# A change to a kernel

A Trainium2 kernel in raw Bass for eight cores. Each change is traced through the code before it is run; then its result is given, and at the end why.

## The reference

~~~python
import math
import jax, jax.numpy as jnp
from jax import lax
import numpy as np
D_MODEL = 1024
BATCH = 16
SEQ = 4096
DEPTH = 2
ATTN_WIDTH = D_MODEL // 2
ATTN_HEAD_DIM = 64
N_ATTN_HEADS = ATTN_WIDTH // ATTN_HEAD_DIM
Q_BLOCK = 128
SSM_WIDTH = D_MODEL // 4
SSM_GROUP_CH = 16
SSM_GROUPS = SSM_WIDTH // SSM_GROUP_CH
SSM_STATE = 64
POOL_WIDTH = D_MODEL // 4
POOL_WINDOWS = (2, 4, 8, 16)
POOL_GROUPS = len(POOL_WINDOWS)
POOL_CH = POOL_WIDTH // POOL_GROUPS
N_BRANCHES = 3
D_FF = 4 * D_MODEL
NORM_EPS = 1e-6
IN_SPLITS = (ATTN_WIDTH, ATTN_WIDTH, ATTN_WIDTH, N_ATTN_HEADS, SSM_WIDTH, POOL_WIDTH, N_BRANCHES * D_MODEL)
IN_COLS = sum(IN_SPLITS)
IN_OFFSETS = tuple(int(o) for o in np.cumsum(IN_SPLITS)[:-1])
def _rms_norm(x, gain):
    xf = x.astype(jnp.float32)
    y = xf * lax.rsqrt(jnp.mean(xf * xf, axis=-1, keepdims=True) + NORM_EPS)
    return y * gain.astype(jnp.float32)
def _forgetting_attention(q, k, v, f_logit, q_gain, k_gain):
    b, s, h, dh = q.shape
    q = _rms_norm(q, q_gain) * (dh ** -0.5)
    k = _rms_norm(k, k_gain)
    v = v.astype(jnp.float32)
    cum = jnp.cumsum(jax.nn.log_sigmoid(f_logit.astype(jnp.float32)), axis=1)
    cum = cum.transpose(0, 2, 1)
    n_blk = s // Q_BLOCK
    q_blocks = q.reshape(b, n_blk, Q_BLOCK, h, dh).transpose(1, 0, 2, 3, 4)
    c_blocks = cum.reshape(b, h, n_blk, Q_BLOCK).transpose(2, 0, 1, 3)
    k_pos = jnp.arange(s)
    def one_block(args):
        blk, qb, cb = args
        q_pos = blk * Q_BLOCK + jnp.arange(Q_BLOCK)
        logits = jnp.einsum('bqhd,bkhd->bhqk', qb, k) + (cb[..., :, None] - cum[..., None, :])
        logits = jnp.where(k_pos[None, :] <= q_pos[:, None], logits, -jnp.inf)
        p = jax.nn.softmax(logits, axis=-1)
        return jnp.einsum('bhqk,bkhd->bqhd', p, v)
    out = lax.map(one_block, (jnp.arange(n_blk), q_blocks, c_blocks))
    return out.transpose(1, 0, 2, 3, 4).reshape(b, s, h * dh)
def _s5_mixer(u, a_re, a_im, log_dt, b_re, b_im, c_re, c_im, d, w_glu):
    bsz, s, _ = u.shape
    f32 = jnp.float32
    uf = u.astype(f32)
    ug = uf.reshape(bsz, s, SSM_GROUPS, SSM_GROUP_CH)
    a_re, a_im = a_re.astype(f32), a_im.astype(f32)
    b_re, b_im = b_re.astype(f32), b_im.astype(f32)
    c_re, c_im = c_re.astype(f32), c_im.astype(f32)
    dt = jnp.exp(log_dt.astype(f32))[:, None]
    mag = jnp.exp(a_re * dt)
    ab_re = mag * jnp.cos(a_im * dt)
    ab_im = mag * jnp.sin(a_im * dt)
    den = a_re * a_re + a_im * a_im
    nr, ni = ab_re - 1.0, ab_im
    coef_re = ((nr * a_re + ni * a_im) / den)[..., None]
    coef_im = ((ni * a_re - nr * a_im) / den)[..., None]
    bb_re = coef_re * b_re - coef_im * b_im
    bb_im = coef_re * b_im + coef_im * b_re
    bu_re = jnp.einsum('gnc,bsgc->bsgn', bb_re, ug)
    bu_im = jnp.einsum('gnc,bsgc->bsgn', bb_im, ug)
    a_seq_re = jnp.broadcast_to(ab_re, (1, s, SSM_GROUPS, SSM_STATE))
    a_seq_im = jnp.broadcast_to(ab_im, (1, s, SSM_GROUPS, SSM_STATE))
    def combine(e1, e2):
        a1r, a1i, b1r, b1i = e1
        a2r, a2i, b2r, b2i = e2
        return (a1r * a2r - a1i * a2i,
                a1r * a2i + a1i * a2r,
                a2r * b1r - a2i * b1i + b2r,
                a2r * b1i + a2i * b1r + b2i)
    _, _, x_re, x_im = lax.associative_scan(combine, (a_seq_re, a_seq_im, bu_re, bu_im), axis=1)
    y = jnp.einsum('gcn,bsgn->bsgc', c_re, x_re) - jnp.einsum('gcn,bsgn->bsgc', c_im, x_im)
    y = y.reshape(bsz, s, SSM_WIDTH) + d.astype(f32) * uf
    y = jax.nn.gelu(y)
    g_a, g_b = jnp.split(y @ w_glu.astype(f32), 2, axis=-1)
    return g_a * jax.nn.sigmoid(g_b)
def _multiscale_pool(p, pool_w, pool_scale):
    bsz, s, _ = p.shape
    pf = p.astype(jnp.float32)
    positions = jnp.arange(1, s + 1, dtype=jnp.float32)
    outs = []
    for g, w in enumerate(POOL_WINDOWS):
        pg = pf[..., g * POOL_CH:(g + 1) * POOL_CH]
        cs = jnp.cumsum(pg, axis=1)
        lagged = jnp.pad(cs, ((0, 0), (w, 0), (0, 0)))[:, :s]
        mean = (cs - lagged) / jnp.minimum(positions, w)[None, :, None]
        outs.append(mean - pg)
    pooled = jnp.stack(outs, axis=2)
    mixed = jnp.einsum('bsgc,gcd->bsgd', pooled, pool_w.astype(jnp.float32))
    return mixed.reshape(bsz, s, POOL_WIDTH) * pool_scale.astype(jnp.float32)
def setup_inputs(seed: int = 0) -> dict:
    key = jax.random.key(seed)
    ks = jax.random.split(key, 32)
    f32 = jnp.float32
    L = DEPTH
    nrm = lambda k, shape, scale: jax.random.normal(k, shape, f32) * scale
    a_im_base = math.pi * jnp.arange(SSM_STATE, dtype=f32)
    return {
        'x': nrm(ks[0], (BATCH, SEQ, D_MODEL), 1.0),
        'mix_norm': 1.0 + nrm(ks[1], (L, D_MODEL), 0.02),
        'w_in': nrm(ks[2], (L, D_MODEL, IN_COLS), D_MODEL ** -0.5),
        'b_forget': jax.random.uniform(ks[3], (L, N_ATTN_HEADS), f32, 1.0, 5.0),
        'q_norm': 1.0 + nrm(ks[4], (L, ATTN_HEAD_DIM), 0.02),
        'k_norm': 1.0 + nrm(ks[5], (L, ATTN_HEAD_DIM), 0.02),
        'ssm_a_re': -0.5 + nrm(ks[6], (L, SSM_GROUPS, SSM_STATE), 0.01),
        'ssm_a_im': a_im_base + nrm(ks[7], (L, SSM_GROUPS, SSM_STATE), 0.01),
        'ssm_log_dt': jax.random.uniform(ks[8], (L, SSM_GROUPS), f32, math.log(1e-3), math.log(1e-1)),
        'ssm_b_re': nrm(ks[9], (L, SSM_GROUPS, SSM_STATE, SSM_GROUP_CH), (2 * SSM_GROUP_CH) ** -0.5),
        'ssm_b_im': nrm(ks[10], (L, SSM_GROUPS, SSM_STATE, SSM_GROUP_CH), (2 * SSM_GROUP_CH) ** -0.5),
        'ssm_c_re': nrm(ks[11], (L, SSM_GROUPS, SSM_GROUP_CH, SSM_STATE), SSM_STATE ** -0.5),
        'ssm_c_im': nrm(ks[12], (L, SSM_GROUPS, SSM_GROUP_CH, SSM_STATE), SSM_STATE ** -0.5),
        'ssm_d': nrm(ks[13], (L, SSM_WIDTH), 1.0),
        'w_glu': nrm(ks[14], (L, SSM_WIDTH, 2 * SSM_WIDTH), SSM_WIDTH ** -0.5),
        'pool_w': nrm(ks[15], (L, POOL_GROUPS, POOL_CH, POOL_CH), POOL_CH ** -0.5),
        'pool_scale': 1.0 + nrm(ks[16], (L, POOL_WIDTH), 0.02),
        'w_br_attn': nrm(ks[17], (L, ATTN_WIDTH, D_MODEL), ATTN_WIDTH ** -0.5),
        'w_br_ssm': nrm(ks[18], (L, SSM_WIDTH, D_MODEL), SSM_WIDTH ** -0.5),
        'w_br_pool': nrm(ks[19], (L, POOL_WIDTH, D_MODEL), POOL_WIDTH ** -0.5),
        'b_gate': nrm(ks[20], (L, N_BRANCHES * D_MODEL), 0.01),
        'w_out': nrm(ks[21], (L, D_MODEL, D_MODEL), D_MODEL ** -0.5),
        'mlp_norm': 1.0 + nrm(ks[22], (L, D_MODEL), 0.02),
        'w_up': nrm(ks[23], (L, D_MODEL, D_FF), D_MODEL ** -0.5),
        'w_down': nrm(ks[24], (L, D_FF, D_MODEL), D_FF ** -0.5),
    }
def reference(x, mix_norm, w_in, b_forget, q_norm, k_norm, ssm_a_re, ssm_a_im, ssm_log_dt,
              ssm_b_re, ssm_b_im, ssm_c_re, ssm_c_im, ssm_d, w_glu, pool_w, pool_scale,
              w_br_attn, w_br_ssm, w_br_pool, b_gate, w_out, mlp_norm, w_up, w_down):
    bsz, s, _ = x.shape
    dt = x.dtype
    for l in range(DEPTH):
        h = _rms_norm(x, mix_norm[l]).astype(dt)
        z = h @ w_in[l]
        q, k, v, f_logit, u_ssm, u_pool, gate_logit = jnp.split(z, IN_OFFSETS, axis=-1)
        heads = (bsz, s, N_ATTN_HEADS, ATTN_HEAD_DIM)
        y_attn = _forgetting_attention(q.reshape(heads), k.reshape(heads), v.reshape(heads),
                                       f_logit + b_forget[l], q_norm[l], k_norm[l]).astype(dt)
        y_ssm = _s5_mixer(u_ssm, ssm_a_re[l], ssm_a_im[l], ssm_log_dt[l], ssm_b_re[l], ssm_b_im[l],
                          ssm_c_re[l], ssm_c_im[l], ssm_d[l], w_glu[l]).astype(dt)
        y_pool = _multiscale_pool(u_pool, pool_w[l], pool_scale[l]).astype(dt)
        gates = jax.nn.sigmoid(gate_logit.astype(jnp.float32) + b_gate[l].astype(jnp.float32))
        gates = gates.reshape(bsz, s, N_BRANCHES, D_MODEL)
        merged = (gates[:, :, 0] * (y_attn @ w_br_attn[l])
                  + gates[:, :, 1] * (y_ssm @ w_br_ssm[l])
                  + gates[:, :, 2] * (y_pool @ w_br_pool[l]))
        x = (x + merged.astype(dt) @ w_out[l]).astype(dt)
        h = _rms_norm(x, mlp_norm[l]).astype(dt)
        act = jnp.square(jax.nn.relu(h @ w_up[l]))
        x = (x + act @ w_down[l]).astype(dt)
    return x
~~~

## The kernel

This version passes the check below. Parts that the changes do not touch are left out, as marked.

~~~python
import contextlib
import math
import numpy as np
import concourse.bass as bass
import concourse.mybir as mybir
from concourse.bass_utils import run_bass_kernel_spmd
F32 = mybir.dt.float32
BF16 = mybir.dt.bfloat16
ALU = mybir.AluOpType
AF = mybir.ActivationFunctionType
AX = mybir.AxisListType
D = 1024
DEPTH = 2
DFF = 4096
NH = 8
DH = 64
INC = 5128
EPS = 1e-6
NCORES = 8
ENGS = ("pe", "act", "dve", "pool", "sp")
N_DMA_SEMS = 12
SAME_ENGINE_SYNC = True
class Buf:
    __slots__ = ("name", "w", "r")
    def __init__(self, name):
        self.name = name
        self.w = None
        self.r = {}
class Op:
    __slots__ = ("eng", "idx", "fn", "deps", "dma", "needs_inc", "sem", "semval")
    def __init__(self, eng, idx, fn, deps, dma):
        self.eng, self.idx, self.fn, self.deps, self.dma = eng, idx, fn, deps, dma
        self.needs_inc = False
        self.sem = None
        self.semval = None
class Sched:
    def __init__(self, nc, es, same_engine_sync=SAME_ENGINE_SYNC):
# ... lines 38 to 43 left out
        self.esem = {e: es.enter_context(nc.semaphore("es_" + e)) for e in ENGS if e != "sp"}
        self.dsem = {}
        for e in ("sp", "act", "pool"):
            for j in range(N_DMA_SEMS):
                self.dsem[(e, j)] = es.enter_context(nc.semaphore(f"ds_{e}_{j}"))
        self.total = {e: 0 for e in ENGS}
        self.nwaits = {e: 0 for e in ENGS}
    def buf(self, name):
        b = self.bufs.get(name)
        if b is None:
            b = self.bufs[name] = Buf(name)
        return b
    def _b(self, x):
        return x if isinstance(x, Buf) else self.buf(x)
    def op(self, eng, fn, reads=(), writes=(), dma=False):
        reads = [self._b(x) for x in reads]
        writes = [self._b(x) for x in writes]
        deps = {}
        for b in reads:
            if b.w is not None:
                deps[id(b.w)] = b.w
        for b in writes:
            if b.w is not None:
                deps[id(b.w)] = b.w
            for o in b.r.values():
                deps[id(o)] = o
        o = Op(eng, len(self.q[eng]), fn, list(deps.values()), dma)
        if dma:
            i = self.ndma[eng]
            self.ndma[eng] += 1
            o.sem = (eng, i % N_DMA_SEMS)
            o.semval = 16 * (i // N_DMA_SEMS + 1)
        self.q[eng].append(o)
        for b in reads:
            key = ("dma", eng, o.idx) if dma else eng
            b.r[key] = o
        for b in writes:
            b.w = o
            b.r = {}
        for d in o.deps:
            if not d.dma:
                d.needs_inc = True
        return o
    def dma(self, eng, out, in_, reads=(), writes=(), **kw):
        return self.op(eng, lambda e: e.dma_start(out=out, in_=in_, **kw), reads, writes, dma=True)
    def emit(self):
# ... lines 90 to 98 left out
        def replay(e, engobj):
            known = {}
            for o in self.q[e]:
# ... lines 102 to 109 left out
                if o.dma and o.semval > 16:
                    k = o.sem
                    waits[k] = max(waits.get(k, 0), o.semval - 16)
                for k, v in waits.items():
                    if known.get(k, 0) < v:
# ... lines 115 to 131 left out
            def _(e):
                replay("sp", e)
            @block.tensor
            def _(e):
                replay("pe", e)
            @block.scalar
            def _(e):
                replay("act", e)
            @block.vector
            def _(e):
                replay("dve", e)
            @block.gpsimd
            def _(e):
                replay("pool", e)
# ... lines 146 to 151 left out
SBUF_KB = 206
class View:
    def __init__(self, c, pfx, banks):
        self.c, self.base, self.pfx = c, c.s, pfx
        self.banks = {k: ["@b%d" % i for i in v] for k, v in banks.items()}
        self.last = {}
        self.snap = None
        self.special = {}
        self.seen = set()
        self.gen = []
        self.ivs = []
        c.views.append(self)
    def zone(self, off, end):
        pos = [int(off * 1024)]
        lim = int(end * 1024)
        def sb(name, shape, dtype, names=None):
            n = 1
            for d in shape[1:]:
                n *= d
            nb = n * (2 if dtype == BF16 else 4)
            nb = (nb + 31) // 32 * 32
            a = pos[0]
            pos[0] = a + nb
            assert pos[0] <= lim, (self.pfx, name, pos[0], lim)
            iv = (a, a + nb)
            self.ivs.append(iv)
            if names is None:
                self.gen.append(iv)
            else:
                for x in names:
                    self.special[x] = iv
            ap = self.c.arena[0:shape[0], a // 4:(a + nb) // 4]
            if dtype != F32:
                ap = ap.bitcast(dtype)
            ap = ap[:, 0:n]
            if len(shape) > 2:
                ks = ["a%d" % i for i in range(len(shape) - 1)]
                ap = ap.rearrange("p (" + " ".join(ks) + ") -> p " + " ".join(ks),
                                  **{k: d for k, d in zip(ks, shape[1:])})
            return ap
        return sb
    def resolve(self, names):
# ... lines 194 to 212 left out
        return out
    def op(self, eng, fn, reads=(), writes=(), dma=False):
        o = self.base.op(eng, fn, self.resolve(reads), self.resolve(writes), dma)
        self.last[("d",) + o.sem if dma else eng] = o
        return o
    def dma(self, eng, out, in_, reads=(), writes=(), **kw):
        return self.op(eng, lambda e: e.dma_start(out=out, in_=in_, **kw), reads, writes, dma=True)
class Ctx:
    def __init__(self, nc, es):
        self.nc = nc
        self.s = Sched(nc, es)
        self.views = []
        self.arena = es.enter_context(nc.sbuf_tensor("arena", [128, SBUF_KB * 256], F32))
        self.psum = es.enter_context(nc.psum_tensor("psum", [128, 4096], F32))
    def ps(self, bank, nb=1):
        return self.psum[:, 512 * bank:512 * (bank + nb)]
    def snapshot(self, ivs, me):
        m = {}
        for v in self.views:
            if v is me or not any(a < d and b > e for (a, d) in ivs for (e, b) in v.ivs):
                continue
            for k, o in v.last.items():
                if k not in m or m[k].idx < o.idx:
                    m[k] = o
        return m
def make_identity(s, ident, name="ident"):
    s.op("pool", lambda e: e.memset(ident[:], 1.0), writes=[name])
    s.op("pool", lambda e: e.affine_select(out=ident[:], in_=ident[:], pattern=[[-1, 128]],
                                           compare_op=ALU.is_equal, fill=0.0, base=0, channel_multiplier=1),
         reads=[name], writes=[name])
def load_w(s, l, dst, src, name, deps):
    if deps is None:
        s.dma("pool", dst, src, writes=[name])
    else:
        s.dma("sp", dst, src, reads=deps, writes=[name])
def phase_a(c, l, NSEQ, S, x_d, P, scr, xname):
    s = View(c, f"a{l}.", {"pA0": [0], "pA1": [1], "pA2": [2], "pA3": [3], "pN0": [4], "pN1": [5], "pP": [6],
                           "pC": [7]})
    TT = 512
    NTS = S // TT
    NT = NSEQ * NTS
    NA = 2056
# ... lines 255 to 260 left out
    R = z("R", [128, TT], F32, ["R"])
# ... lines 262 to 265 left out
    onesf = z("onesf", [128, 128], F32, ["onesf"])
    ident = z("ident", [128, 128], BF16, ["ident"])
    identf = z("identf", [128, 128], F32, ["identf"])
    blk = z("blk", [128, 128], BF16, ["blk"])
    mtmp = z("mtmp", [128, 128], F32, ["mtmp"])
    mrat = z("mrat", [128, 128], F32, ["mrat"])
    iot = z("iot", [128, 128], F32, ["iot"])
    z = s.zone(198, 206)
    h0 = z("h0", [128, 8, TT], BF16, ["hT0"])
    z = s.zone(134, 198)
    iot_i = z("iot_i", [128, 128], mybir.dt.int32)
    trone = z("trone", [128, 512], F32)
    MT = z("MT", [128, 12, 128], BF16)
    X = [X0, z("X1", [128, 8, TT], F32)]
    hT = [h0, z("hT1", [128, 8, TT], BF16)]
    sq = [z(f"sq{i}", [128, TT], BF16) for i in range(3)]
    lnq = [z("lnq", [128, TT], F32)]
    rq = [z(f"rq{i}", [128, TT], F32) for i in range(2)]
    qa = [z(f"qa{i}", [128, TT], BF16) for i in range(3)]
    vst = [z("vst", [128, 8, 4, 64], BF16)]
    UT = [z("UT", [128, 2, 8, 8, 8], F32)]
    ub = [z(f"ub{i}", [128, 4, 256], BF16) for i in range(2)]
    fl = [z(f"fl{i}", [128, 4, 8], F32) for i in range(2)]
    cc = [z(f"cc{i}", [8, TT], F32) for i in range(2)]
    r1 = acc[1][0:8]
    c3 = [z("c3", [8, 3, TT], BF16)]
# ... lines 292 to 294 left out
    pP = c.ps(6)
    pC = c.ps(7)
    mul, add, sub = ALU.mult, ALU.add, ALU.subtract
    def load(i):
        if i < NT:
            s.dma("sp", X[i % 2][:], x_d[:, i * TT:(i + 1) * TT].rearrange("(k p) t -> p k t", p=128),
                  reads=xname(i), writes=[f"X{i % 2}"])
# ... lines 302 to 317 left out
    for i, nm in ((0, "q_norm"), (1, "k_norm")):
        for hh in range(2):
            s.dma("act", qkg[64 * hh:64 * hh + 64, i:i + 1], P[nm][l].rearrange("(d o) -> d o", o=1),
                  writes=[f"qkg{i}{hh}"], allow_slow_non_contiguous=True)
    s.dma("act", bfg[:], P["b_forget"][l:l + 1, :].partition_broadcast(128), writes=["bfg"])
    s.op("dve", lambda e: e.memset(onesf[:], 1.0), writes=["onesf"])
    s.op("dve", lambda e: e.memset(blk[:], 0.0), writes=["blk"])
    for hh in range(2):
        s.op("dve", lambda e, hh=hh: e.memset(blk[64 * hh:64 * hh + 64, 64 * hh:64 * hh + 64], 1.0), writes=["blk"])
    TS(s, "dve", qkg[:, 0:1], qkg[:, 0:1], DH ** -0.5, mul, ["qkg00", "qkg01"], ["qkg0"])
    CP(s, "dve", qkg[:, 1:2], qkg[:, 1:2], ["qkg10", "qkg11"], ["qkg1"])
    def consts():
        make_identity(s, ident)
        CP(s, "dve", identf[:], ident[:], ["ident"], ["identf"])
        s.op("pool", lambda e: e.memset(trone[:], 1.0), writes=["trone"])
        s.op("pool", lambda e: e.affine_select(out=trone[:], in_=trone[:], pattern=[[1, 512]],
                                               compare_op=ALU.is_ge, fill=0.0, base=0, channel_multiplier=-1),
             reads=["trone"], writes=["trone"])
        s.op("pool", lambda e: e.iota(iot_i[:], pattern=[[1, 128]], base=0, channel_multiplier=0), writes=["iot_i"])
        CP(s, "dve", iot[:], iot_i[:], ["iot_i"], ["iot"])
    def make_mt():
        for g, w in enumerate(POOL_WINDOWS):
            s.op("pool", lambda e, w=w: e.memset(mtmp[:], 1.0 / w), reads=["mtmp", "mrat", "MT"], writes=["mtmp"])
            s.op("pool", lambda e: e.affine_select(out=mtmp[:], in_=mtmp[:], pattern=[[1, 128]], compare_op=ALU.is_ge,
                                                   fill=0.0, base=0, channel_multiplier=-1),
                 reads=["mtmp"], writes=["mtmp"])
            s.op("pool", lambda e, w=w: e.affine_select(out=mtmp[:], in_=mtmp[:], pattern=[[-1, 128]],
                                                        compare_op=ALU.is_ge, fill=0.0, base=w - 1,
                                                        channel_multiplier=1),
                 reads=["mtmp"], writes=["mtmp"])
            TT_(s, "pool", MT[:, g * 3 + 0, :], mtmp[:], identf[:], sub, ["mtmp", "identf"], ["MT"])
            TS(s, "dve", mrat[:], iot[:], 1.0, add, ["iot"], ["mrat"])
            s.op("dve", lambda e: e.reciprocal(out=mrat[:], in_=mrat[:]), reads=["mrat"], writes=["mrat"])
            TS(s, "dve", mrat[:], mrat[:], float(w), mul, ["mrat"], ["mrat"], scalar2=1.0, op1=ALU.max)
            TT_(s, "dve", mrat[:], mrat[:], mtmp[:], mul, ["mrat", "mtmp"], ["mrat"])
            TT_(s, "dve", MT[:, g * 3 + 2, :], mrat[:], identf[:], sub, ["mrat", "identf"], ["MT"])
            s.op("pool", lambda e, w=w: e.memset(mtmp[:], 1.0 / w), reads=["mtmp", "mrat", "MT"], writes=["mtmp"])
            s.op("pool", lambda e, w=w: e.affine_select(out=mtmp[:], in_=mtmp[:], pattern=[[-1, 128]],
                                                        compare_op=ALU.is_ge, fill=0.0, base=-(129 - w),
                                                        channel_multiplier=1),
                 reads=["mtmp"], writes=["mtmp"])
            CP(s, "pool", MT[:, g * 3 + 1, :], mtmp[:], ["mtmp"], ["MT"])
# ... lines 360 to 374 left out
        for _ in range(3):
# ... lines 376 to 395 left out
    def back(i):
        if i < 0 or i >= NT:
            return
        q_, tq = divmod(i, NTS)
        b = i % 2
        F, fn = fl[b], f"fl{b}"
        fv = F[:].rearrange("p a h -> p (a h)")
        ACTF(s, fv, fv, AF.Exp, [fn], [fn], scale=-1.0)
        ACTF(s, fv, fv, AF.Ln, [fn], [fn], scale=1.0, bias=1.0)
        yield
        yield
        for j in range(4):
            MM(s, pC[0:8, 128 * j:512], fv[:, 8 * j:8 * j + 8], trone[:, 0:512 - 128 * j], [fn, "trone"], ["pC"],
               start=(j == 0), stop=(j == 3))
        CC, cn = cc[b], f"cc{b}"
        C3, c3n = c3[0], "c3"
        if tq == 0:
            TS(s, "dve", CC[:], pC[0:8, :], -1.0, mul, ["pC"], [cn])
        else:
            TS(s, "dve", CC[:], pC[0:8, :], -1.0, mul, ["pC", f"cc{1 - b}"], [cn], scalar2=cc[1 - b][:, TT - 1:TT],
               op1=add)
        yield
        U, un = ub[b], f"ub{b}"
        UP, upn = ub[1 - b], f"ub{1 - b}"
        YP, yn = ypT[0], "ypT"
        for kc in range(2):
            for g in (2 * kc, 2 * kc + 1):
                po = 64 * (g % 2)
                for j in range(4):
                    o = pP[po:po + 64, j * 128:(j + 1) * 128]
                    lhs = U[:, j, 64 * g:64 * g + 64]
                    if tq == 0 and j == 0:
                        MM(s, o, lhs, MT[:, g * 3 + 2, :], [un, "MT"], ["pP"])
                    else:
                        MM(s, o, lhs, MT[:, g * 3 + 0, :], [un, "MT"], ["pP"], start=True, stop=False)
                        prv = U[:, j - 1, 64 * g:64 * g + 64] if j else UP[:, 3, 64 * g:64 * g + 64]
                        MM(s, o[:, 0:16], prv, MT[:, g * 3 + 1, 0:16], [un if j else upn, "MT"], ["pP"], start=False,
                           stop=True)
                yield
            CP(s, "dve" if kc else "act", YP[:, kc, :], pP[:], ["pP"], [yn])
            yield
        s.dma("sp", scr["ypoolT"][q_, :, tq * TT:(tq + 1) * TT].rearrange("(k p) t -> p k t", p=128), YP[:],
              reads=[yn], writes=[f"@yp{q_}_{tq}"])
        CP(s, "dve", C3[:, 0, :], CC[:], [cn], [c3n])
        TT_(s, "dve", r1[:], CC[:], C3[:, 0, :], sub, [cn, c3n], ["acc1"])
# ... lines 441 to 445 left out
    def slots(i):
        out = []
        for n in range(4):
            out.append(("q", n))
            out.append(("k", n))
        out += [("u", 0), ("u", 1), ("f", 0), ("v", 0), ("f", 1), ("v", 1), ("f", 2), ("v", 2), ("f", 3), ("v", 3)]
        return [(i, k, n) for (k, n) in out]
# ... lines 453 to 455 left out
        q_, tq = divmod(i, NTS)
# ... lines 457 to 471 left out
        q_, tq = divmod(i, NTS)
# ... lines 473 to 512 left out
    def step(gens):
        for g in list(gens):
            try:
                next(g)
            except StopIteration:
                gens.remove(g)
# ... lines 519 to 533 left out
def make_scratch(nc, NSEQ, S):
    T = NSEQ * S
    QT = SSM_QT
# ... lines 537 to 546 left out
    return {k: nc.dram_tensor("scr_" + k, shp, dt).ap() for k, (shp, dt) in shapes.items()}
PARAM_SHAPES = {
# ... lines 549 to 556 left out
def declare_params(nc):
    return {k: nc.dram_tensor(k, shp, F32, kind="ExternalInput").ap() for k, shp in PARAM_SHAPES.items()}
def TT_(s, eng, out, in0, in1, op, reads, writes):
    return s.op(eng, lambda e: e.tensor_tensor(out=out, in0=in0, in1=in1, op=op), reads, writes)
def TS(s, eng, out, in0, scalar1, op0, reads, writes, scalar2=None, op1=None):
    if op1 is None:
        return s.op(eng, lambda e: e.tensor_scalar(out=out, in0=in0, scalar1=scalar1, scalar2=None, op0=op0),
                    reads, writes)
    return s.op(eng, lambda e: e.tensor_scalar(out=out, in0=in0, scalar1=scalar1, scalar2=scalar2, op0=op0, op1=op1),
                reads, writes)
def ACTF(s, out, in_, func, reads, writes, scale=1.0, bias=None):
    if bias is None:
        return s.op("act", lambda e: e.activation(out=out, in_=in_, func=func, scale=scale), reads, writes)
    return s.op("act", lambda e: e.activation(out=out, in_=in_, func=func, scale=scale, bias=bias), reads, writes)
def CP(s, eng, out, in_, reads, writes):
    if eng == "act":
        return s.op("act", lambda e: e.copy(out=out, in_=in_), reads, writes)
    return s.op(eng, lambda e: e.tensor_copy(out=out, in_=in_), reads, writes)
def MM(s, out, lhsT, rhs, reads, writes, start=True, stop=True):
    return s.op("pe", lambda e: e.matmul(out, lhsT=lhsT, rhs=rhs, start=start, stop=stop), reads, writes)
def TR(s, out, in_, ident, reads, writes):
    return s.op("pe", lambda e: e.transpose(out=out, in_=in_, identity=ident), reads, writes)
TWO_PI = 2.0 * math.pi
MAGIC = 12582912.0
def sincos(s, eng, ang, o_sin, o_cos, t1, t2, rd, tag):
    n1, n2 = "sc1" + tag, "sc2" + tag
    for which, o in (("s", o_sin), ("c", o_cos)):
        if which == "s":
            TS(s, eng, t1, ang, 1.0 / TWO_PI, ALU.mult, rd, [n1])
        else:
            TS(s, eng, t1, ang, 1.0 / TWO_PI, ALU.mult, rd, [n1], scalar2=0.25, op1=ALU.add)
        TS(s, eng, t2, t1, MAGIC, ALU.add, [n1], [n2])
        TS(s, eng, t2, t2, MAGIC, ALU.subtract, [n2], [n2])
        TT_(s, eng, t2, t1, t2, ALU.subtract, [n1, n2], [n2])
        ACTF(s, o, t2, AF.Sin, [n2], [("sin" if which == "s" else "cos") + tag], scale=TWO_PI * (1 - 1e-6))
POOL_WINDOWS = (2, 4, 8, 16)
def run_gens(gens):
    gens = list(gens)
    while gens:
        for g in list(gens):
            try:
                next(g)
            except StopIteration:
                gens.remove(g)
def ssm_background(c, l, NSEQ, S, P, scr):
    s = View(c, f"g{l}.", {"bg0": [6], "bg1": [7]})
    bgp = [c.ps(6), c.ps(7)]
    sb = s.zone(66, 194)
    NTS = S // SSM_QT
    QT = SSM_QT
    JQ = QT // 64
    NQ = S // QT
    NS = S // 64
    NC8 = S // 8
    mul, add, sub = ALU.mult, ALU.add, ALU.subtract
    identf = sb("identf", [128, 128], F32)
    ident = sb("identb", [128, 128], BF16)
# ... lines 614 to 628 left out
    cc = sb("ccs", [128, 3, 8, 16], F32)
    C0 = [sb(f"C0{i}", [128, 2, 128], BF16) for i in range(2)]
    BP = [sb(f"BP{i}", [128, 2, 64, 16], BF16) for i in range(2)]
# ... lines 632 to 636 left out
    cn = [t[0:32, 0:1024].rearrange("p (k n) -> p k n", n=128) for t in ufr[0:2]]
    U = sb("U", [128, 16, NC8], BF16)
# ... lines 639 to 646 left out
    W_ = [sb(f"W_{i}", [128, QT], BF16) for i in range(2)]
    YS = [sb(f"YS{i}", [128, 2, QT], BF16) for i in range(2)]
    bk = [0]
    def bank():
        i = bk[0] % 2
        bk[0] += 1
        return bgp[i], f"bg{i}"
# ... lines 654 to 664 left out
    for part, nm in ((0, "ssm_b_re"), (1, "ssm_b_im")):
        s.dma("act", bst[:, part, :, :], P[nm][l].rearrange("(k gl) n c -> (gl n) k c", gl=2), writes=[f"bst{part}"])
    for part, nm in ((0, "ssm_c_re"), (1, "ssm_c_im")):
# ... lines 668 to 680 left out
    def setup():
# ... lines 682 to 718 left out
        for part in range(2):
# ... lines 720 to 725 left out
        for part in range(2):
# ... lines 727 to 763 left out
        def products(k):
# ... lines 765 to 787 left out
            for part in range(2):
                CP(s, "dve", C0[z][:, part, 0:16], cc[:, 0 if part == 0 else 2, k], ["cs0", "cs2"], [f"C0{z}"])
                CP(s, "dve", C0[z][:, part, 16:128], wCA[z][:, part, 0:7, :].rearrange("p e c -> p (e c)"),
                   [f"wCA{z}"], [f"C0{z}"])
                CP(s, "dve", bz[z][:, part, 112:128], bb[:, part, k], [f"bb{part}"], [f"bz{z}"])
            s.dma("sp", scr["wca"][k], wCA[z][:].rearrange("p a e c -> p (a e c)"), reads=[f"wCA{z}"],
                  writes=[f"@dca{k}"])
            yield
        def mats(k):
            z = k % 2
            for part in range(2):
                PB, pbn = bank()
                tv = PB[:].bitcast(BF16)
                for m in range(8):
                    TR(s, tv[:, m * 128:(m + 1) * 128],
                       BP[z][:, part, 8 * m:8 * m + 8, :].rearrange("p e c -> p (e c)"), ident[:],
                       [f"BP{z}", "identb"], [pbn])
                yield
                CP(s, "dve" if part else "act", wBT[z][:, part], tv.rearrange("p (m n) -> p m n", m=8), [pbn], [f"wBT{z}"])
                yield
            s.dma("sp", scr["wbt"][k], wBT[z][:].rearrange("p a m n -> p (a m n)"), reads=[f"wBT{z}"],
                  writes=[f"@dbt{k}"])
            for gl in range(2):
                rr = slice(64 * gl, 64 * gl + 64)
                for half in range(2):
                    PB, pbn = bank()
                    if half == 0:
                        for tq in range(8):
                            for part in range(2):
                                MM(s, PB[:, 16 * tq:128], bz[z][rr, part, 112 - 16 * tq:240 - 16 * tq],
                                   C0[z][rr, part, 0:128 - 16 * tq], [f"bz{z}", f"C0{z}"], [pbn],
                                   start=(tq == 0 and part == 0), stop=False)
                        for part in range(2):
                            MM(s, PB[:, 128:512], BP[z][rr, part, 56:64, :].rearrange("p e c -> p (e c)"),
                               wCA[z][rr, part, 0:24, :].rearrange("p e c -> p (e c)"), [f"BP{z}", f"wCA{z}"], [pbn],
                               start=False, stop=(part == 1))
                    else:
                        for part in range(2):
                            MM(s, PB[:], BP[z][rr, part, 56:64, :].rearrange("p e c -> p (e c)"),
                               wCA[z][rr, part, 24:56, :].rearrange("p e c -> p (e c)"), [f"BP{z}", f"wCA{z}"], [pbn],
                               start=(part == 0), stop=(part == 1))
                    yield
                    CP(s, "dve", wM[z][:, gl, 4 * half:4 * half + 4, :], PB[:].rearrange("p (d m) -> p d m", d=4),
                       [pbn], [f"wM{z}"])
                    yield
            s.dma("sp", scr["wm"][k], wM[z][:].rearrange("p g d m -> p (g d m)"), reads=[f"wM{z}"], writes=[f"@dm{k}"])
            yield
# ... lines 835 to 852 left out
        def loadbt(gp):
            s.dma("sp", wBT[gp % 2][:].rearrange("p a m n -> p (a m n)"), scr["wbt"][gp], reads=[f"@dbt{gp}"],
                  writes=[f"wBT{gp % 2}"])
        loadbt(0)
        loadbt(1)
        for _ in range(10):
# ... lines 859 to 898 left out
    def outputs(q):
        uv = U[:].rearrange("p g (Q m j) -> p g Q m j", Q=NQ, m=8)
        xv = Xb[:].rearrange("p a k (Q j) -> p a k Q j", Q=NQ)
        def loads(gp):
            if gp >= 8:
                return
            z = gp % 2
            s.dma("sp", wM[z][:].rearrange("p g d m -> p (g d m)"), scr["wm"][gp], reads=[f"@dm{gp}"],
                  writes=[f"wM{z}"])
            s.dma("sp", wCA[z][:].rearrange("p a e c -> p (a e c)"), scr["wca"][gp], reads=[f"@dca{gp}"],
                  writes=[f"wCA{z}"])
            s.dma("sp", uf[gp % 3][:], scr["su"][q, 2 * gp:2 * gp + 2].rearrange("g t c Q x -> (t c) g (Q x)"),
                  reads=[f"@su{q}_{tq}_{2 * gp + g}" for tq in range(NTS) for g in range(2)],
                  writes=[f"uf{gp % 3}"])
        loads(0)
        loads(1)
        for _ in range(3):
            yield
        def elem(g, Y, yn):
            i2 = g % 2
            V, vn, Z, zn = yv[i2], f"yv{i2}", y2[i2], f"y2{i2}"
            G, gn = gy[g % 3], f"gy{g % 3}"
            ui = (g // 2) % 3
            s.op("dve", lambda e: e.scalar_tensor_tensor(
                out=V[:], in0=uf[ui][:, g % 2, :], scalar=dcol[:, g:g + 1], in1=Y[:, 0:NC8], op0=mul, op1=add),
                reads=[f"uf{ui}", yn, "dcol"], writes=[vn])
            TT_(s, "pool", Z[:], V[:], V[:], mul, [vn], [zn])
            yield
            s.op("dve", lambda e: e.scalar_tensor_tensor(
                out=Z[:], in0=Z[:], scalar=1.0 / 0.044715, in1=V[:], op0=add, op1=mul), reads=[zn, vn], writes=[zn])
            ACTF(s, Z[:], Z[:], AF.Tanh, [zn], [zn], scale=0.7978845608028654 * 0.044715)
            yield
            s.op("dve", lambda e: e.scalar_tensor_tensor(
                out=G[:], in0=Z[:], scalar=1.0, in1=V[:], op0=add, op1=mul), reads=[zn, vn], writes=[gn])
            s.dma("sp", scr["gy"][q, g].rearrange("t c x -> (t c) x"), G[:], reads=[gn], writes=[f"@gy{g}"])
            yield
        def mms(g):
            z = (g // 2) % 2
            k, gl = divmod(g, 2)
            rr = slice(64 * gl, 64 * gl + 64)
            Y, yn = bgp[g % 2], f"bg{g % 2}"
            yo = Y[:, 0:NC8].rearrange("p (Q m j) -> p Q m j", Q=NQ, m=8)
            for d in range(8):
                MM(s, yo[:, :, d:8, :], wM[z][:, gl, d, :], uv[:, g, :, 0:8 - d, :], [f"U_{k}", f"wM{z}"], [yn],
                   start=(d == 0), stop=False)
                if d == 3:
                    yield
            yield
            for m in range(8):
                for part in range(2):
                    MM(s, yo[:, :, m, :], wCA[z][rr, part, 8 * m:8 * m + 8, :].rearrange("p e c -> p (e c)"),
                       xv[rr, part, k, :, :], ["Xb", f"wCA{z}"], [yn], start=False, stop=(m == 7 and part == 1))
                if m == 3:
                    yield
# ... lines 953 to 968 left out
    def glu(q):
        T = U[:].rearrange("p (kc t) x -> p kc t x", kc=2)
# ... lines 971 to 980 left out
        for _ in range(8):
            yield
        for Q in range(NQ):
            O, on = YS[Q % 2], f"YS{Q % 2}"
            for kc2 in range(2):
                B, bn = bank()
                A, an = bank()
                for (dstp, dn, off) in ((B, bn, 256), (A, an, 0)):
                    for kc in range(2):
                        MM(s, dstp[:, 0:QT], wglu[:, kc, off + 128 * kc2:off + 128 * kc2 + 128],
                           T[:, kc, :, Q * 64:(Q + 1) * 64], ["wglu"] + tn, [dn], start=(kc == 0), stop=(kc == 1))
                ACTF(s, sg[kc2][:], B[:, 0:QT], AF.Tanh, [bn], [f"sg{kc2}"], scale=0.5)
                yield
                s.op("dve", lambda e, kc2=kc2, A=A: e.scalar_tensor_tensor(
                    out=W_[kc2][:], in0=sg[kc2][:], scalar=1.0, in1=A[:, 0:QT], op0=add, op1=mul),
                    reads=[f"sg{kc2}", an], writes=[f"W_{kc2}"])
                CP(s, "pool", O[:, kc2, :].rearrange("p (j m t) -> p t m j", m=8, t=8),
                   W_[kc2][:].rearrange("p (t m j) -> p t m j", t=8, m=8), [f"W_{kc2}"], [on])
                yield
            s.dma("sp", scr["yssmT"][q, :, Q * QT:(Q + 1) * QT].rearrange("(kc p) t -> p kc t", p=128), O[:],
                  reads=[on], writes=[f"@ys{q}_{Q}"])
            yield
# ... lines 1003 to 1008 left out
        yield from glu(q)
SSM_QT = 512
def phase_b(c, l, NSEQ, S, P, scr, precast):
    s = View(c, f"b{l}.", {"pS0": [0, 1], "pS1": [2, 3], "pO0": [4], "pO1": [5]})
    NJ = S // 128
    NI = NJ // 4
    NTS = S // 512
    sb = s.zone(0, 66)
    ident = sb("ident", [128, 128], BF16)
    msk = sb("msk", [128, 256], BF16)
    vh = [sb(f"vh{i}", [128, NJ, 128], BF16) for i in range(2)]
    qT = [sb(f"qT{i}", [128, S], BF16) for i in range(2)]
    kT = [sb(f"kT{i}", [128, S], BF16) for i in range(2)]
    NPT = 4
    pT = [sb(f"pT{i}", [128, 2, 512], BF16) for i in range(NPT)]
    yb = [sb(f"yb{i}", [64, 512], BF16) for i in range(2)]
    oc_ = [sb(f"oc{i}", [128, 512], F32) for i in range(2)]
    rc = sb("rc", [64, 512], F32)
    NPS = 2
    pS = [c.ps(0, 2), c.ps(2, 2)]
    pO = [c.ps(4), c.ps(5)]
    heads = [(q_, h) for q_ in range(NSEQ) for h in range(8)]
    def load(g):
        if g >= len(heads):
            return
        q_, h = heads[g]
        b = g % 2
        s.dma("sp", kT[b][0:64, :], scr["kT"][q_, h], reads=[f"@k{q_}_{t}_{h // 2}" for t in range(NTS)],
              writes=[f"kT{b}"])
        s.dma("sp", qT[b][0:64, :], scr["qT"][q_, h], reads=[f"@q{q_}_{t}_{h // 2}" for t in range(NTS)],
              writes=[f"qT{b}"])
        s.dma("sp", qT[b][96:99, :], scr["c3"][q_, h], reads=[f"@c{q_}_{t}" for t in range(NTS)], writes=[f"qc{b}"])
        s.dma("sp", kT[b][64:67, :], scr["c3"][q_, h], reads=[f"@c{q_}_{t}" for t in range(NTS)], writes=[f"kc{b}"])
        s.dma("sp", vh[b][:, :, 0:64], scr["v"][q_, h], reads=[f"@v{q_}_{t}" for t in range(NTS)], writes=[f"vh{b}"])
    for i in range(2):
        s.op("dve", lambda e, i=i: e.memset(qT[i][64:128, :], 0.0), writes=[f"qT{i}", f"qc{i}"])
        s.op("dve", lambda e, i=i: e.memset(kT[i][64:128, :], 0.0), writes=[f"kT{i}", f"kc{i}"])
        s.op("dve", lambda e, i=i: e.memset(qT[i][64:67, :], -1.0), writes=[f"qT{i}", f"qc{i}"])
        s.op("dve", lambda e, i=i: e.memset(kT[i][96:99, :], 1.0), writes=[f"kT{i}", f"kc{i}"])
        s.op("pool", lambda e, i=i: e.memset(vh[i][:], 1.0), writes=[f"vh{i}"])
    make_identity(s, ident)
    s.op("pool", lambda e: e.memset(msk[:], 1.0), writes=["msk"])
    s.op("pool", lambda e: e.affine_select(out=msk[:], in_=msk[:], pattern=[[1, 256]], compare_op=ALU.is_ge,
                                           fill=0.0, base=-128, channel_multiplier=-1), reads=["msk"], writes=["msk"])
    TS(s, "dve", msk[:], msk[:], -1.0, ALU.add, ["msk"], ["msk"], scalar2=1.0e30, op1=ALU.mult)
    LOOK = 2
    pairs = []
    for g, (q_, h) in enumerate(heads):
        for i4 in range(NI):
            for jp in range(2 * i4 + 2):
                pairs.append((g, q_, h, i4, jp))
    def stage1(t):
        g, q_, h, i4, jp = pairs[t]
        b = g % 2
        PS, psn = pS[t % NPS], f"pS{t % NPS}"
        PT, ptn = pT[t % NPT], f"pT{t % NPT}"
        c0 = 256 if jp == 2 * i4 + 1 else 0
        for u in range(2):
            j = 2 * jp + u
            jj = j - 4 * i4
            MM(s, PS[:, u * 512 + c0:u * 512 + 512], kT[b][:, j * 128:(j + 1) * 128],
               qT[b][:, i4 * 512 + c0:(i4 + 1) * 512], [f"qT{b}", f"kT{b}", f"qc{b}", f"kc{b}"], [psn], start=True,
               stop=(jj < 0))
            if jj >= 0:
                MM(s, PS[:, u * 512 + c0:u * 512 + jj * 128 + 128], ident[:], msk[:, 128 - 128 * u:256],
                   ["ident", "msk"], [psn], start=False, stop=True)
        ACTF(s, PT[:, :, c0:512], PS[:].rearrange("p (u x) -> p u x", u=2)[:, :, c0:512], AF.Exp, [psn], [ptn])
    def stage2(t):
        g, q_, h, i4, jp = pairs[t]
        b = g % 2
        PT, ptn = pT[t % NPT], f"pT{t % NPT}"
        gi = g * NI + i4
        PO, pon = pO[gi % 2], f"pO{gi % 2}"
        for u in range(2):
            j = 2 * jp + u
            cb = 128 * max(0, j - 4 * i4)
            MM(s, PO[:, cb:512], vh[b][:, j, :], PT[:, u, cb:512], [ptn, f"vh{b}"], [pon],
               start=(j == 0), stop=(j == 4 * i4 + 3))
        if jp == 2 * i4 + 1:
            Y, yn = yb[gi % 2], f"yb{gi % 2}"
            OC, ocn = oc_[gi % 2], f"oc{gi % 2}"
            CP(s, "dve", OC[:], PO[:], [pon], [ocn])
            s.op("dve", lambda e: e.reciprocal(out=rc[:], in_=OC[64:128, :]), reads=[ocn], writes=["rc"])
            TT_(s, "dve", Y[:], OC[0:64, :], rc[:], ALU.mult, [ocn, "rc"], [yn])
            s.dma("pool", scr["yattnT"][q_, h * 64:(h + 1) * 64, i4 * 512:(i4 + 1) * 512], Y[:], reads=[yn],
                  writes=[f"@ya{q_}_{h}_{i4}"])
            if i4 == NI - 1:
                load(g + 2)
    yield "pre"
    load(0)
    load(1)
    bg = ssm_background(c, l, NSEQ, S, P, scr)
    nb = len(pairs)
    n_steps = BG_STEPS if S == 4096 else 1
    done = 0
    alive = True
    pre = list(precast)
    for t in range(nb + LOOK):
        if t < nb:
            stage1(t)
        while alive and (done < (t + 1) * n_steps / nb):
            try:
                next(bg)
                done += 1
            except StopIteration:
                alive = False
        if pre and t % 16 == 8:
            dst, srcw, nm = pre.pop(0)
            s.dma("pool", dst, srcw, writes=[nm])
        if t >= LOOK:
            stage2(t - LOOK)
    for _ in bg:
        pass
    for dst, srcw, nm in pre:
        s.dma("pool", dst, srcw, writes=[nm])
BG_STEPS = 600
def phase_c(c, l, NSEQ, S, x_d, xout_d, P, scr, xname):
    s = View(c, f"c{l}.", {"pg0": [0], "pg1": [1], "pbr0": [2], "pbr1": [3], "pbr2": [4], "po0": [5], "po1": [6],
                           "pss": [7]})
    TT = 512
    NTS = S // TT
    NT = NSEQ * NTS
    z = s.zone(0, 70)
    hT = [z(f"hT{i}", [128, 8, TT], BF16) for i in range(2)]
    yT = [z(f"yT{i}", [128, 8, TT], BF16) for i in range(2)]
# ... lines 1134 to 1138 left out
    R = z("R", [128, TT], F32)
# ... lines 1140 to 1142 left out
    X = [z(f"X{i}", [128, 8, TT], F32) for i in range(2)]
# ... lines 1144 to 1150 left out
    ident = z("ident", [128, 128], BF16)
    identf = z("identf", [128, 128], F32)
    onesf = z("onesf", [128, 128], F32)
    BD = z("BD", [128, 2, 128], F32)
    BDT = z("BDT", [128, 2, 128], BF16)
# ... lines 1156 to 1162 left out
    mul, add, sub = ALU.mult, ALU.add, ALU.subtract
    def load(i):
        if i >= NT:
            return
        q_, tq = divmod(i, NTS)
        b = i % 2
        ts = slice(tq * TT, (tq + 1) * TT)
        s.dma("sp", hT[b][:], scr["hT"][:, i * TT:(i + 1) * TT].rearrange("(k p) t -> p k t", p=128),
              reads=[f"@hT{i}"], writes=[f"hT{b}"])
        s.dma("sp", yT[b][:, 0:4, :], scr["yattnT"][q_, :, ts].rearrange("(k p) t -> p k t", p=128),
              reads=[f"@ya{q_}_{h}_{tq}" for h in range(8)], writes=[f"ya{b}"])
        s.dma("sp", yT[b][:, 4:6, :], scr["yssmT"][q_, :, ts].rearrange("(k p) t -> p k t", p=128),
              reads=[f"@ys{q_}_{tq}"], writes=[f"ys{b}"])
        s.dma("sp", yT[b][:, 6:8, :], scr["ypoolT"][q_, :, ts].rearrange("(k p) t -> p k t", p=128),
              reads=[f"@yp{q_}_{tq}"], writes=[f"yp{b}"])
    def loadx(i):
        if i < NT:
            s.dma("sp", X[i % 2][:], x_d[:, i * TT:(i + 1) * TT].rearrange("(k p) t -> p k t", p=128),
                  reads=xname(i), writes=[f"X{i % 2}_{oc}" for oc in range(8)])
    wsrc = scr["wg"].rearrange("(k p) n -> p k n", p=128)
    wgd = [f"@wg{k}" for k in range(8)]
    def loadwg(m2):
        for b in range(3):
            o = b * D + 256 * m2
            s.dma("sp", wgs[m2][:, :, b, :], wsrc[:, :, o:o + 256], reads=wgd, writes=[f"wg{b}_{m2}"])
# ... lines 1188 to 1224 left out
    def mcs(i, mc):
# ... lines 1226 to 1229 left out
        Y = yT[b2]
# ... lines 1231 to 1263 left out
    def tail(i):
        b2 = i % 2
        Xt, xn = X[b2], f"X{b2}"
        allx = [xn + f"_{oc}" for oc in range(8)]
        s.dma("act", xout_d[:, i * TT:(i + 1) * TT].rearrange("(k p) t -> p k t", p=128), Xt[:], reads=allx,
              writes=[f"@xc{l}_{i}"])
        MM(s, pss[:], onesf[:], acc[:], ["onesf", "acc"], ["pss"])
        ACTF(s, lnx[:], pss[:], AF.Ln, ["pss"], ["lnx"], scale=1.0 / D, bias=EPS)
        ACTF(s, R[:], lnx[:], AF.Exp, ["lnx"], ["R"], scale=-0.5)
    def tail2(i, kcs):
        b2 = i % 2
        Xt, xn = X[b2], f"X{b2}"
        for kc in kcs:
            s.op("dve", lambda e, kc=kc: e.scalar_tensor_tensor(
                out=h2[:, kc, :], in0=Xt[:, kc, :], scalar=gcol[:, kc:kc + 1], in1=R[:], op0=mul, op1=mul),
                reads=[xn + f"_{kc}", "gcol", "R"], writes=["h2"])
        if 7 in kcs:
            s.dma("sp", scr["h2T"][:, i * TT:(i + 1) * TT].rearrange("(k p) t -> p k t", p=128), h2[:], reads=["h2"],
                  writes=[f"@h2_{i}"])
# ... lines 1283 to 1298 left out
def phase_mlp(c, l, T, x_d, scr, xout_d, hook):
    s = View(c, f"m{l}.", {"pu0": [0], "pu1": [1], "pu2": [2], "pu3": [3], "pd0": [4], "pd1": [5], "pd2": [6],
                           "pd3": [7]})
    TT = 512
    NT = T // TT
# ... lines 1304 to 1306 left out
    NX = 6
# ... lines 1308 to 1315 left out
    def load(i):
        if i < NT:
            s.dma("sp", hT[i % 2][:], scr["h2T"][:, i * TT:(i + 1) * TT].rearrange("(k p) t -> p k t", p=128),
                  reads=[f"@h2_{i}"], writes=[f"hT{i % 2}"])
    def loadup(g):
        s.dma("sp", wup[g][:], scr["wup"].rearrange("(k p) n -> p k n", p=128)[:, :, 512 * g:512 * g + 512],
              reads=[f"@wup{k}" for k in range(8)], writes=[f"wup{g}"])
# ... lines 1323 to 1334 left out
    def up(i):
        H, hn = hT[i % 2], f"hT{i % 2}"
        for fc in range(32):
            Pb, pb = pu[fc % 4], f"pu{fc % 4}"
            for kc in range(8):
                MM(s, Pb[:], wup[fc // 4][:, kc, 128 * (fc % 4):128 * (fc % 4) + 128], H[:, kc, :],
                   [f"wup{fc // 4}", hn], [pb], start=(kc == 0), stop=(kc == 7))
            A, an = actT[:, fc, :], f"actT{fc}"
            R, rn = rl[fc % 3], f"rl{fc % 3}"
            ACTF(s, R[:], Pb[:], AF.Relu, [pb], [rn])
            TT_(s, "dve", A, R[:], Pb[:], ALU.mult, [pb, rn], [an])
    def down(i, post):
        ring = []
        def loadr(oc):
            z = nr[0] % NX
            nr[0] += 1
            s.dma("sp", xr[z][:], x_d[oc * 128:(oc + 1) * 128, i * TT:(i + 1) * TT], reads=[f"@xc{l}_{i}"],
                  writes=[f"xr{z}"])
            ring.append(z)
# ... lines 1354 to 1377 left out
def upto(gen, mark):
    for v in gen:
        if v == mark:
            return True
    return False
# ... lines 1383 to 1404 left out
def build_full(NSEQ, S, depth=DEPTH):
    T = NSEQ * S
    NT = T // 512
    nc = bass.Bass("TRN2", target_bir_lowering=False)
    x = nc.dram_tensor("x", [D, T], F32, kind="ExternalInput").ap()
    y = nc.dram_tensor("y", [D, T], F32, kind="ExternalOutput").ap()
    P = declare_params(nc)
    scr = make_scratch(nc, NSEQ, S)
# ... lines 1413 to 1418 left out
            def xname(i, l=l):
                return [f"@x{l}_{i}_{oc}" for oc in range(8)] if l else []
# ... lines 1421 to 1439 left out
_NC_CACHE = {}
def make_in_map(inputs, cid, NSEQ):
    x = np.asarray(inputs["x"], dtype=np.float32)
    S = x.shape[1]
    m = {"x": np.ascontiguousarray(x[cid * NSEQ:(cid + 1) * NSEQ].reshape(NSEQ * S, D).T)}
    for k in PARAM_SHAPES:
        m[k] = np.ascontiguousarray(np.asarray(inputs[k], dtype=np.float32))
    return m
def read_out(y, NSEQ, S):
    return np.asarray(y).T.reshape(NSEQ, S, D)
def kernel(**inputs):
    B, S, _ = np.asarray(inputs["x"]).shape
    NSEQ = B // NCORES
# ... lines 1453 to 1463 left out
~~~

## The check

Each version is built for the chip and then run in the instruction-level simulator with its race detector on. The run must end, and the outputs must be finite and agree with the reference within bounds. A version can fail by a data race, a semaphore race, a deadlock, NaN or inf, wrong values, a read of memory that it has not written, or a refusal by the build. The simulator fills memory that was never written with NaN and refuses most reads of bytes that still belong to an earlier tile.

## Change 1, to the kernel above

~~~diff
--- before.py
+++ after.py
@@ -274,7 +274,7 @@
     h0 = z("h0", [128, 8, TT], BF16, ["hT0"])
     z = s.zone(134, 198)
     iot_i = z("iot_i", [128, 128], mybir.dt.int32)
-    trone = z("trone", [128, 512], F32)
+    trif = z("trif", [128, 128], F32)
     MT = z("MT", [128, 12, 128], BF16)
     X = [X0, z("X1", [128, 8, TT], F32)]
     hT = [h0, z("hT1", [128, 8, TT], BF16)]
@@ -329,10 +329,10 @@
     def consts():
         make_identity(s, ident)
         CP(s, "dve", identf[:], ident[:], ["ident"], ["identf"])
-        s.op("pool", lambda e: e.memset(trone[:], 1.0), writes=["trone"])
-        s.op("pool", lambda e: e.affine_select(out=trone[:], in_=trone[:], pattern=[[1, 512]],
+        s.op("pool", lambda e: e.memset(trif[:], 1.0), writes=["trif"])
+        s.op("pool", lambda e: e.affine_select(out=trif[:], in_=trif[:], pattern=[[1, 128]],
                                                compare_op=ALU.is_ge, fill=0.0, base=0, channel_multiplier=-1),
-             reads=["trone"], writes=["trone"])
+             reads=["trif"], writes=["trif"])
         s.op("pool", lambda e: e.iota(iot_i[:], pattern=[[1, 128]], base=0, channel_multiplier=0), writes=["iot_i"])
         CP(s, "dve", iot[:], iot_i[:], ["iot_i"], ["iot"])
     def make_mt():
@@ -405,15 +405,16 @@
         yield
         yield
         for j in range(4):
-            MM(s, pC[0:8, 128 * j:512], fv[:, 8 * j:8 * j + 8], trone[:, 0:512 - 128 * j], [fn, "trone"], ["pC"],
-               start=(j == 0), stop=(j == 3))
+            MM(s, pC[0:8, 128 * j:128 * j + 128], fv[:, 8 * j:8 * j + 8], trif[:], [fn, "trif"], ["pC"])
         CC, cn = cc[b], f"cc{b}"
         C3, c3n = c3[0], "c3"
-        if tq == 0:
-            TS(s, "dve", CC[:], pC[0:8, :], -1.0, mul, ["pC"], [cn])
-        else:
-            TS(s, "dve", CC[:], pC[0:8, :], -1.0, mul, ["pC", f"cc{1 - b}"], [cn], scalar2=cc[1 - b][:, TT - 1:TT],
-               op1=add)
+        for j in range(4):
+            o = slice(128 * j, 128 * j + 128)
+            if j == 0 and tq == 0:
+                TS(s, "dve", CC[:, o], pC[0:8, o], -1.0, mul, ["pC"], [cn])
+            else:
+                pv, pvn = (CC[:, 128 * j - 1:128 * j], cn) if j else (cc[1 - b][:, TT - 1:TT], f"cc{1 - b}")
+                TS(s, "dve", CC[:, o], pC[0:8, o], -1.0, mul, ["pC", pvn], [cn], scalar2=pv, op1=add)
         yield
         U, un = ub[b], f"ub{b}"
         UP, upn = ub[1 - b], f"ub{1 - b}"
@@ -1015,7 +1016,7 @@
     NTS = S // 512
     sb = s.zone(0, 66)
     ident = sb("ident", [128, 128], BF16)
-    msk = sb("msk", [128, 256], BF16)
+    msk = sb("msk", [128, 128], BF16)
     vh = [sb(f"vh{i}", [128, NJ, 128], BF16) for i in range(2)]
     qT = [sb(f"qT{i}", [128, S], BF16) for i in range(2)]
     kT = [sb(f"kT{i}", [128, S], BF16) for i in range(2)]
@@ -1048,8 +1049,8 @@
         s.op("pool", lambda e, i=i: e.memset(vh[i][:], 1.0), writes=[f"vh{i}"])
     make_identity(s, ident)
     s.op("pool", lambda e: e.memset(msk[:], 1.0), writes=["msk"])
-    s.op("pool", lambda e: e.affine_select(out=msk[:], in_=msk[:], pattern=[[1, 256]], compare_op=ALU.is_ge,
-                                           fill=0.0, base=-128, channel_multiplier=-1), reads=["msk"], writes=["msk"])
+    s.op("pool", lambda e: e.affine_select(out=msk[:], in_=msk[:], pattern=[[1, 128]], compare_op=ALU.is_ge,
+                                           fill=0.0, base=0, channel_multiplier=-1), reads=["msk"], writes=["msk"])
     TS(s, "dve", msk[:], msk[:], -1.0, ALU.add, ["msk"], ["msk"], scalar2=1.0e30, op1=ALU.mult)
     LOOK = 2
     pairs = []
@@ -1070,8 +1071,8 @@
                qT[b][:, i4 * 512 + c0:(i4 + 1) * 512], [f"qT{b}", f"kT{b}", f"qc{b}", f"kc{b}"], [psn], start=True,
                stop=(jj < 0))
             if jj >= 0:
-                MM(s, PS[:, u * 512 + c0:u * 512 + jj * 128 + 128], ident[:], msk[:, 128 - 128 * u:256],
-                   ["ident", "msk"], [psn], start=False, stop=True)
+                MM(s, PS[:, u * 512 + jj * 128:u * 512 + jj * 128 + 128], ident[:], msk[:], ["ident", "msk"], [psn],
+                   start=False, stop=True)
         ACTF(s, PT[:, :, c0:512], PS[:].rearrange("p (u x) -> p u x", u=2)[:, :, c0:512], AF.Exp, [psn], [ptn])
     def stage2(t):
         g, q_, h, i4, jp = pairs[t]
~~~

### Trace

1. The hunks in order.
   - Phase a zone (134, 198): `trone` [128,512] F32 becomes `trif` [128,128] F32.
   - `consts`: memset and affine_select now build `trif`, with pattern `[[1, 128]]`.
   - `back`: four matmuls into bank 7 (`pC[0:8]`) write 128 columns each with default start and stop. CC is then filled by four chained tensor_scalar ops.
   - Phase b: `msk` shrinks from [128,256] to [128,128].
   - Its affine_select has base 0 in place of -128.
   - `stage1`: the mask matmul covers only columns `jj*128 .. jj*128+128` of each half of `PS` (banks 0-1 or 2-3).

2. Space and placement. `trone` took 2048 bytes per partition and `trif` takes 512, so later tiles of that zone move down by 1536 bytes. `msk` goes from 512 to 256 bytes, so phase b's later tiles move down by 256. All of these are multiples of 32, and the tiles still pass through `z` or `sb`, which record their intervals. Both zones shrink, so no limit is approached.

3. Who writes `trif` before its first read? The Pool memset writes "trif", the affine_select reads and writes it, and the matmul lists it in its reads. `op` takes `b.w` as a dependency each time. The select keeps 1 where t - k >= 0, which is the inclusive prefix matrix. Any other use of `trone` would have to lie in a left-out line, and none is printed.

4. Does start=True four times in bank 7 destroy earlier columns? For j=0 columns 0:128 are written, j=1 128:256, j=2 256:384, j=3 384:512. The Trainium skill's PSUM page says `first_mm` clears the written bits of the bank and not its data, and then overwrites its own elements. No later matmul accumulates on these columns, so all 512 remain valid. The DVE reads name "pC", whose last writer is the j=3 matmul. Matmuls complete in program order according to the skill's TensorE page, so the other three are done as well.

5. Is the chained sum the same? Before, column block j received every full total of earlier blocks plus its own prefix, and was then negated. Now:
   - tq=0, j=0: CC[0:128] = -prefix.
   - j=1: -prefix + CC[:,127:128].
   - j=2 uses column 255, and j=3 uses column 383.
   - tq>0, j=0 adds `cc[1-b][:, 511:512]`, the previous tile's last value.
   By induction each block has the same cumulative value, up to fp32 rounding.

6. Is the chain ordered on DVE? The skill warns that a [P,1] scalar operand from the preceding DVE op is read stale without a semaphore. Each op from j=1 on reads `cn`, whose `b.w` is the preceding op, so the dependency is listed and `needs_inc` is set. `SAME_ENGINE_SYNC = True`; the wait itself is in left-out lines of `replay`. The cross-tile read names `cc{1-b}`, and its later overwrite takes that reader from `b.r`. Source and destination columns are disjoint. The immediate -1.0 with a pointer scalar2 has fp32 operands at partition 0 and is legal.

7. Mask contents. The new select keeps 1 for query t >= key k; subtracting 1 and scaling gives 0 or -1e30. In `PS` the partition is the key and the column is the query, because `kT` is stationary. The orientation is right. Over the diagonal block `ident` times `msk` accumulates on a score matmul that started the bank with start=True and stop=False.

8. Which columns did the old mask cover? At i4=0, jp=0, u=0: jj=0, c0=0, columns 0:128, slice 128:256, triangle only. At u=1: jj=1, columns 0:256, slice 0:256, so columns 0:128 got -1e30 everywhere and 128:256 the triangle. At jp=1, c0=256: u=0 has jj=2 and columns 256:384; u=1 has jj=3 and columns 256:512, again with a fully masked first 128. At i4=7 the last pair, jp=15, has j=30 and 31, hence the same two cases. For jp < 2*i4 no mask is applied, before or after.

9. Are the newly unmasked columns consumed? `stage2` uses `cb = 128 * max(0, j - 4 * i4)`: for u=1, jj=1 it reads PT from 128, and for jj=3 from 384. Columns 0:128 and 256:384 of the u=1 half are never multiplied into `PO`. The attention value therefore does not depend on them.

10. Are they still computed? The activation is `PT[:, :, c0:512]` with `AF.Exp` over both halves. For jj=1 it evaluates exp on u=1 columns 0:128, with keys 128..255 against queries 0..127. For jj=3 it does so with keys 384..511 against queries 256..383. These bytes are written by the score matmul, so there is no uninitialised read. Their size is the open matter.

11. How large are those scores? The `qT`/`kT` extra rows give cum_q - cum_k. Cum decreases with position, and here the key is later, so the difference is positive: the sum of softplus(-f) over up to 255 positions. `b_forget` is uniform on 1 to 5, 16 draws over two layers. The projection adds noise of about unit variance, since h is normalised and `w_in` is scaled by D**-0.5. At bias 1 the mean of softplus(-f) is about 0.40, giving 255 * 0.40 = 102. At 1.2 it is about 0.35, giving 89. The q.k term adds several units at its extremes, and the window sum fluctuates by about 5 around its mean.

12. Does exp overflow? Both fp32 and bf16 end near exp(88.7). Heads with bias below roughly 1.4 can pass that at the far corner. The chance that at least one of 16 draws lies there is about 1 - 0.9^16 = 0.81. Such a head writes inf into `PT`. Under the old mask these positions received -1e30 and gave 0. The diagonal blocks stay masked, and lower blocks have nonpositive decay terms, so only these columns are exposed.

13. Can that inf reach an output? By step 9 it does not go through `PO`, and the slot's next user rewrites the columns it reads. The fault is therefore an inf on the way, in `PT`, provided the intermediate value is held against the kernel.

14. Weighing. The cumulative-sum rewrite closes on the `cn` dependency and on disjoint PSUM columns. Narrowing the mask leaves the used probabilities unchanged but lets `AF.Exp` see future-key scores near or above 88.7. The forecast is an inf produced by the activation in `stage1`. The uncertainty lies in the drawn biases and in whether an unread inf counts.

Verdict before the run: it produces NaN or inf (chance of passing: 40 in 100).

### Result

The version produced NaN or inf.

~~~text
NonfiniteError: dt.float32@psum_set:[[4096, 128], [1, 1024]]_acted has 242 nonfinite elements, 0.18463134765625%
~~~

## Trying a fix

Steps 10 to 12 found it: exp of unmasked future-key scores. The 1024 columns in the message are both halves of `PS` with c0=0, and 242 of 128*1024 is its 0.1846 percent. The narrowed mask line set it off; `AF.Exp` must skip the columns that `stage2` skips.

~~~diff
--- before.py
+++ after.py
@@ -1074,5 +1074,10 @@
                 MM(s, PS[:, u * 512 + jj * 128:u * 512 + jj * 128 + 128], ident[:], msk[:], ["ident", "msk"], [psn],
                    start=False, stop=True)
-        ACTF(s, PT[:, :, c0:512], PS[:].rearrange("p (u x) -> p u x", u=2)[:, :, c0:512], AF.Exp, [psn], [ptn])
+        if jp >= 2 * i4:
+            for u in range(2):
+                cb = c0 + 128 * u
+                ACTF(s, PT[:, u, cb:512], PS[:, u * 512 + cb:u * 512 + 512], AF.Exp, [psn], [ptn])
+        else:
+            ACTF(s, PT[:, :, c0:512], PS[:].rearrange("p (u x) -> p u x", u=2)[:, :, c0:512], AF.Exp, [psn], [ptn])
     def stage2(t):
         g, q_, h, i4, jp = pairs[t]
~~~

On diagonal pairs the activations start at columns 0 and 128, or 256 and 384, exactly the `cb` of `stage2`. Every future key left in those ranges lies in a masked triangle, so exp stays finite. The new risk is one more ScalarE operation per diagonal pair; the second write of `ptn` depends on the first, so the matmul's wait covers both. No space is added. A fault in the cumulative-sum rewrite could still be hidden, but its dependencies close. Chance of passing: 93 in 100.

The patched version passed the check.

The run confirms that the check no longer sees a nonfinite value; it was not made on a chip. The patch cures the fault for the check and keeps the narrow mask, giving up the single activation on diagonal pairs. "must skip" is too strong: masking those columns before exp would also do. That the matmul's wait covers both writes rests on the left-out wait code of `replay`. No other printed place needs mending.

## Why change 1 failed

The check refuses a nonfinite activation result even where nothing reads it; that follows from the message, the columns `stage2` reads and the run that passed once exp skipped the others. Before the change the wider mask added -1e30 from `c0` up to the triangle, so exp gave 0 in those columns. By the code `stage2` starts at `cb` and never reads them, so a chip's output would not be harmed (not run).

On a chip. Only the checker objects to this; by the code and the pages no harm to the result on a chip follows (not run).

The trace in hindsight. Steps 8 to 12 decided it, and step 9 gave the bound that the patched version uses for its activations. Recounting the mask slices, the 102 and 89, and the 0.81 gives the same values. The result settles both doubts of step 14: some future-key score was large enough to overflow, though the message names no head or bias, and an inf that nothing reads does count. Whether the block under `jj = 3` also overflows was not shown by any run. Step 6 rested on the left-out wait code of `replay`; the passing run says nothing against it.

To carry over. When a causal mask is narrowed to the diagonal block, compare its columns with those the exponential still evaluates, not only with those later multiplied. Bound the unmasked future-key scores, whose decay term here is positive, against 88.7.
